# A change to a kernel

A Trainium2 kernel in raw Bass. Each change is traced through the code before it is run; then its result is given, and at the end why.

## The inputs

From the reference program:

~~~python
D_MODEL = 1024
BATCH = 1
SEQ = 256
DEPTH = 2
N_META = 16
BLOCK = 128
PAD = BLOCK - N_META
MLA_HEADS = 8
MLA_NOPE = 64
MLA_ROPE = 32
MLA_QK = MLA_NOPE + MLA_ROPE
MLA_V = 64
Q_LORA = 384
KV_LORA = 256
ROPE_BASE = 10000.0
FOX_HEADS = 8
FOX_DIM = 64
CONV_WIDTH = 3
D_FF = 4 * D_MODEL
EPS = 1e-6
NEG = -1e30
N_EVEN = (DEPTH + 1) // 2
N_ODD = DEPTH // 2
ATTN_SPLITS = (Q_LORA, KV_LORA, MLA_ROPE, FOX_HEADS * FOX_DIM, FOX_HEADS * FOX_DIM, FOX_HEADS * FOX_DIM, FOX_HEADS)
ATTN_IN = Q_LORA + KV_LORA + MLA_ROPE + 3 * FOX_HEADS * FOX_DIM + FOX_HEADS
MIX_OUT = MLA_HEADS * MLA_V + FOX_HEADS * FOX_DIM
N_MIXERS = 2
N_ATTN_LAYERS = (DEPTH + 1) // 2
N_MLSTM_LAYERS = DEPTH // 2
DA_HEADS = 8
DA_HEAD_DIM = 64
DA_V_DIM = 2 * DA_HEAD_DIM
DA_PROJ = 3 * DA_HEADS * 2 * DA_HEAD_DIM
Q_BLOCK = 128
REL_BUCKETS = 32
REL_MAX_DIST = 128
ML_HEADS = 4
ML_V_DIM = D_MODEL // ML_HEADS
ML_QK_DIM = ML_V_DIM // 2
ML_CHUNK = 64
CONV_WIDTH_2 = 4
D_FF_2 = 4 * D_MODEL
def setup_inputs(seed=0):
    out = dict(first_inputs(seed))
    for name, value in second_inputs(seed + 1).items():
        if name != "x":
            out[name + "_2"] = value
    return out
def setup_inputs(seed=0):
    import zlib
    import numpy as np
    out = dict(_drawn_inputs(seed))
    spreads = {}
    factors = {'g_mix': 3.331,
     'g_mlp': 3.057,
     'g_cq': 8.0,
     'g_ckv': 8.0,
     'g_q_mla': 8.0,
     'g_k_mla': 8.0,
     'g_q_fox': 8.0,
     'g_k_fox': 8.0,
     'b_forget': 64.0,
     'attn_lambda_q1_2': 200.0,
     'attn_lambda_k1_2': 3.395,
     'attn_lambda_q2_2': 23.208,
     'mlstm_norm_2': 13.216,
     'mlstm_b_i_2': 200.0,
     'mlstm_conv_b_2': 200.0,
     'mlstm_head_norm_2': 128.321,
     'rel_bias_2': 4.664,
     'attn_norm_2': 8.0,
     'attn_lambda_k2_2': 8.0,
     'attn_subln_2': 8.0,
     'mlp_norm_2': 8.0,
     'mlstm_conv_w_2': 4.613}
    for name, (base, spread) in spreads.items():
        noise = np.random.default_rng([zlib.crc32(name.encode()), seed]).standard_normal(out[name].shape)
        drawn = base * np.exp(spread * noise) if base else spread * noise
        out[name] = __import__('jax').numpy.asarray(drawn.astype(out[name].dtype))
    for name, factor in factors.items():
        out[name] = (out[name] * factor).astype(out[name].dtype)
    return out
~~~

## The kernel

This version passes the check below. Parts that the changes do not touch are left out, as marked.

~~~python
from contextlib import ExitStack
import concourse.bass as bass
from concourse import mybir
F32 = mybir.dt.float32
F32R = mybir.dt.float32r
ALU = mybir.AluOpType
ACT = mybir.ActivationFunctionType
P = 128
D = 1024
KB = D // P
N_META, SEQ = 16, 256
T = N_META + SEQ
# ... lines 13 to 19 left out
TQ = 96
NT = 3
HEADS = 8
NOPE, ROPE, QK, DV = 64, 32, 96, 64
Q_LORA, KV_LORA = 384, 256
CQB, CKVB = Q_LORA // P, KV_LORA // P
FOX = 64
# ... lines 27 to 29 left out
S = SEQ
TS = S // P
# ... lines 32 to 36 left out
RAW = 4
RING = 4
PSR = 4
MISC = 4
# ... lines 41 to 74 left out
def plan():
    blocks, groups, base = [], 0, {}
    def add(stage, kind, count, per_group):
        nonlocal groups
        base[stage] = (len(blocks), groups)
        for n in range(count):
            blocks.append((kind, groups + n // per_group, n % per_group))
        groups += -(-count // per_group)
    add("a_in", "std", 4, 2)
    add("a_flog", "flog", 1, 1)
    add("a_rest", "std", 14, 2)
# ... lines 86 to 90 left out
    add("up0", "std", FB, 2)
    add("dn0", "std", FB, 2)
    add("c_in", "std", 3 * KB, 2)
# ... lines 94 to 103 stand in the diff
    add("m_in", "std", 4, 2)
    add("m_gate", "gate", 1, 1)
    add("m_rest", "std", 20, 2)
    add("m_out", "std", KB, 2)
    add("up3", "std", FB, 2)
    add("dn3", "std", FB, 2)
    return blocks, base
# ... lines 111 to 121 left out
def build(nc, d, out):
    blocks, base = plan()
    n_blocks = len(blocks)
    B = {k: v[0] for k, v in base.items()}
    G = {k: v[1] for k, v in base.items()}
# ... lines 127 to 129 left out
    counts = [("a_in", 19), ("a_uk", 16), ("a_of", 8), ("a_om", 8), ("up0", 32), ("dn0", 8), ("c_in", 24),
              ("c_out", 8), ("up1", 32), ("dn1", 8), ("d_in", 24), ("d_out", 8), ("up2", 32), ("dn2", 8),
# ... lines 132 to 140 left out
            ("b", row_b["attn_norm_2"]), ("b", row_b["mlp_norm_2"]), ("b", row_b["mlstm_norm_2"]),
            ("b", row_b["mlp_norm_2"] + 8), ("b", row_b["final_norm_2"])]
    MLP = [HALOED, LAST, LAST, LAST]
# ... lines 144 to 150 stand in the diff
            return ctx.enter_context(nc.semaphore(name))
        PS = ctx.enter_context(nc.psum_tensor("PS", [P, 8, 512], F32))
        raw = [sb(f"raw{i}", [P, 2 * D]) for i in range(RAW)]
# ... lines 154 to 158 left out
        ident, ones = sb("ident", [P, P]), sb("ones", [P, P])
# ... lines 160 to 166 left out
        lam = sb("lam", [P, 12])
# ... lines 168 to 173 left out
        with ExitStack() as s:
# ... lines 175 to 177 left out
            lam_in, lam_tmp = sb("lam_in", [P, 4, DV], F32, s), sb("lam_tmp", [P, 2, DV], F32, s)
        with ExitStack() as s:
# ... lines 180 to 184 left out
            vtok, otok = sb("vtok", [TQ, NT, 2 * HEADS * DV], F32, s), sb("otok", [TQ, 2, NT, P], F32, s)
# ... lines 186 to 192 left out
        with ExitStack() as s:
            cg, gg = sb("cg", [P, KB, T - HALO], F32, s), sb("gg", [P, KB, T - HALO], F32, s)
            cy, cs = sb("cy", [P, KB, S], F32, s), sb("cs", [P, 2, S], F32, s)
# ... lines 196 to 206 stand in the diff
        with ExitStack() as s:
            mz = sb("mz", [P, 3 * KB * S], F32, s)
            mqk, mt1 = sb("mqk", [P, KB * S], F32, s), sb("mt1", [P, KB * S], F32, s)
# ... lines 210 to 218 left out
        names = """w_hi w_lo w_used psum_read const_in vec_in x_in lam_in_s rel_in rel_out mask_in rel_spread bias_in sel_in
# ... lines 220 to 224 left out
            d_rt d_rtok d_zero d_hi d_lo d_s d_max d_exp d_ratio d_first d_prob d_t d_pt d_o d_osq d_ss d_ln d_rs d_res lam_dot lam_exp lam_done
            ms_done mg_zero m_scaled mq_first mq_conv mq_conv_odd mq_odd_step mq_log mq_arg mq_exp mq_done ms_log ms_arg m_vt m_vtok mg_abs mg_ln mg_rows mg_t mg_u
            m_bc m_arg m_w m_causal m_s m_pr m_nd m_em m_abs m_dmax m_rden m_hn m_hsq m_ss m_ln m_rs m_out""".split()
        Z = {n: sem(n) for n in names}
        w_hi, w_lo, w_used, psum_read = Z["w_hi"], Z["w_lo"], Z["w_used"], Z["psum_read"]
        block = ctx.enter_context(nc.Block())
        def std(ap):
# ... lines 232 to 246 left out
        def part_view(buf, b):
            kind = blocks[b][0]
            r = buf[b % RING]
            if kind == "std":
                return std(r[:, :])
            if kind == "flog":
                return std(r[:, :])[:, :, 0:HEADS]
            if kind == "gate":
                return std(r[:, :])[:, :, 0:64].rearrange("p k (a c) -> p k a c", a=2)[:, :, :, 0:ML_HEADS]
# ... lines 256 to 261 left out
        def at(buf, n, tok):
            if isinstance(buf, tuple):
# ... lines 264 to 270 left out
            return hid2[:, n * 2 * count:(n + 1) * 2 * count].rearrange("p (a t) -> p a t", a=2)
        def d_map(buf, n, m):
# ... lines 273 to 278 stand in the diff
            which, col = GAIN[n]
            return (vec_a if which == "a" else vec_b)[:, bass.ds(k + col, 1)]
# ... lines 281 to 284 left out
        def f32(ap):
            return ap.bitcast(F32)
        def kpn(w):
            return w.rearrange("(k p) n -> p k n", p=P)
        def bank(stage, o):
            if stage == "d_in":
# ... lines 291 to 295 left out
        N_D = HEADS * TS
# ... lines 297 to 305 left out
        QK_LOG = (2, 4, 8, 10, 13, 14, 16, 17)
# ... lines 307 to 311 left out
        D_AT = (12, 16, 19, 22)
        G_AT = (15, 19)
# ... lines 314 to 318 left out
        LATENT = {13: 4, 15: 2, 16: 3, 17: 0, 18: 1}
        LATENT_SQ = (act_r[:, 0, :], act_r[:, 1, :], act_s[:, 0, :], act_s[:, 1, :], tmp[:, 0, :])
# ... lines 321 to 337 stand in the diff
            return j - (j > 4) - (j > 14)
        def z_mla(v):
# ... lines 340 to 342 left out
        def d_z(j):
            return (act_r, act_s)[j // 2 % 2][:, j % 2, 0:S]
        def d_zs(j):
            return (act_r, act_s)[j // 2 % 2][:, :, 0:S]
        def tiles_at(table, s):
            return [n for n, at_step in enumerate(table) if at_step == s]
# ... lines 349 to 353 left out
        def _(sp):
            def load(g, src, i=0, width=2 * P, kbs=KB):
                if g >= RAW:
                    sp.wait_ge(w_lo, i + (last_block[g - RAW] + 1))
                dst = raw[g % RAW][:, 0:kbs * width].rearrange("p (k c) -> p k c", k=kbs)
                sp.dma_start(dst, src).then_inc(raw_ready[g % RAW], 16)
# ... lines 360 to 408 left out
        def _(act):
            A = nc.scalar.activation
            def split_hi(b, i=0, per=8):
# ... lines 412 to 417 left out
                A(part_view(whi, b), raw_view(b), ACT.Copy).then_inc(w_hi, 1)
            def split_hi_half(b, half):
# ... lines 420 to 423 left out
                ins = A(half_view(part_view(whi, b), half), half_view(raw_view(b), half), ACT.Copy)
                if half:
                    ins.then_inc(w_hi, 1)
            def rms(idx, dst, width, count, done, upto):
                act.wait_ge(Z["norm_mm"], idx + 1)
                A(lnv[:, 0:count], PS[:, MISC, 0:count], ACT.Ln, bias=eps[:, 0:1], scale=1.0 / width).then_inc(Z["norm_ln"], 1)
                act.wait_ge(Z["norm_ln"], idx + 1)
                A(dst[:, 0:count], lnv[:, 0:count], ACT.Exp, scale=-0.5).then_inc(done, 1)
# ... lines 432 to 437 left out
            def residual(n, k, tok, ready, i=0):
# ... lines 439 to 441 left out
                if n < 8:
                    A(at(xh, kk, tok), at(h, kk, tok), ACT.Copy, scale=gain(n, kk)).then_inc(Z["x_hi"], 1)
# ... lines 444 to 492 left out
            for n, name in enumerate(("attn_lambda_q1_2", "attn_lambda_k1_2", "attn_lambda_q2_2", "attn_lambda_k2_2")):
                act.dma_start(lam_in[:, n, :], bass.AP(d[name].tensor, 0, [[0, P], [1, DV]])).then_inc(Z["lam_in_s"], 16)
# ... lines 495 to 501 left out
            A(lam[:, 2:4], lam[:, 0:2], ACT.Exp).then_inc(Z["lam_exp"], 1)
# ... lines 503 to 520 left out
            def head_rstd(u):
# ... lines 522 to 525 left out
                A(ars[:, u % 4, :], PS[:, MISC, 0:T], ACT.Ln, bias=eps[:, 0:1] if fox else 0.0,
                  scale=1.0 / FOX if fox else 1.0 / QK).then_inc(Z["hln"], 1)
                act.wait_ge(Z["hln"], u + 1)
                A(ars[:, u % 4, :], ars[:, u % 4, :], ACT.Exp, scale=-0.5).then_inc(Z["hrs"], 1)
# ... lines 530 to 540 left out
            for j in range(A_LEAD):
# ... lines 542 to 551 left out
                if j == 5:
                    act.wait_ge(Z["fg_abs"], 1)
                    A(fgate[:, 2, :], fgate[:, 1, :], ACT.Exp, scale=-1.0).then_inc(Z["fg_ln"], 1)
                    act.wait_ge(Z["fg_ln"], 1)
                    A(fgate[:, 2, :], fgate[:, 2, :], ACT.Ln, bias=1.0).then_inc(Z["fg_ln"], 1)
# ... lines 557 to 561 left out
            for n in range(-1, N_A + 3):
# ... lines 563 to 567 left out
                if n >= 8 and (n - 8) % (2 * NT) == 0:
                    p = (n - 8) // (2 * NT)
                    act.wait_ge(Z["a_ot"], p + 1)
                    A(at(yh, (p + 4) % 8, FULL), PS[:, SIDE, 0:T], ACT.Copy).then_inc(Z["y_hi"], 1)
# ... lines 572 to 579 left out
                if 2 <= n <= 12 and n % 2 == 0:
                    act.wait_ge(psum_read, j + 1)
                    if j in LATENT:
                        c = LATENT[j]
                        g = va("g_cq", c) if c < CQB else va("g_ckv", c - CQB)
                        A(at(ch, c, FULL), a_z(z_in(j))[:, 0:T], ACT.Copy, scale=g).then_inc(Z["c_hi"], 1)
# ... lines 586 to 588 left out
                if n == 10:
                    act.wait_ge(Z["c_row"], 2)
                    A(lnv[:, :], rstd2[:, :], ACT.Ln).then_inc(Z["c_ln"], 1)
                    act.wait_ge(Z["c_ln"], 1)
                    A(lnv[:, :], lnv[:, :], ACT.Exp, scale=-0.5).then_inc(Z["c_ln"], 1)
# ... lines 594 to 603 left out
            for j in range(3 * KB):
                f = j % KB
                split_hi(B["c_in"] + j + RING)
                if KB <= j < 2 * KB:
                    act.wait_ge(psum_read, O["c_in"] + j + 1)
                    A(cy[:, f, :], gg[:, f, 0:S], ACT.Copy, scale=va("conv_w", f)).then_inc(Z["cc_w0"], 1)
                if j >= 2 * KB:
                    act.wait_ge(Z["cs_ready"], f + 1)
                    A(at(yh, f, LAST), cs[:, f % 2, :], ACT.Copy).then_inc(Z["y_hi"], 1)
            out_proj("c_out", 3, LAST)
            mlp(1, LAST)
            act.wait_ge(w_used, B["d_in"])
# ... lines 616 to 619 left out
            def d_exp(n):
                act.wait_ge(Z["d_max"], n + 1)
                if n >= 2:
                    act.wait_ge(Z["d_prob"], n - 1)
                for m in range(2):
                    A(d_map(d_e, n, m), d_map(d_sm, n, m), ACT.Exp, scale=-1.0, bias=d_st[:, 1, 2 * n + m:2 * n + m + 1],
                      accum_out=d_st[:, 2, 2 * n + m:2 * n + m + 1]).then_inc(Z["d_exp"], 1)
            def d_weigh(n):
                act.wait_ge(Z["d_ratio"], n + 1)
                if n >= 2:
                    act.wait_ge(Z["d_t"], n - 1)
                A(d_a[:, n % 2, 0:P * (n % TS + 1)], d_map(d_e, n, 0), ACT.Copy, scale=d_st[:, 4, 2 * n:2 * n + 1]).then_inc(Z["d_first"], 1)
# ... lines 632 to 640 stand in the diff
                    act.wait_ge(Z["d_ss"], hd - 1)
                A(d_sq[:, hd % 2, :], PS[:, O_BANK[hd], 0:S], ACT.Square).then_inc(Z["d_osq"], 1)
            def d_rstd(hd):
                act.wait_ge(Z["d_ss"], hd + 1)
                if hd >= 2:
                    act.wait_ge(Z["d_res"], hd - 1)
# ... lines 647 to 652 stand in the diff
            for s in range(D_STEPS):
                for n in tiles_at(D_S_AT, s - 4):
                    d_prob_t(n)
                for hd in tiles_at(D_H_AT, s - 1):
                    d_square(hd)
                for hd in tiles_at(D_H_AT, s - 2):
                    d_rstd(hd)
                for hd in tiles_at(D_H_AT, s - 3):
                    d_y_hi(hd)
                if s < D_STEPS - 1:
                    split_hi(B["d_in"] + s + RING)
                for n in tiles_at(D_S_AT, s - 1):
                    d_exp(n)
                for n in tiles_at(D_S_AT, s - 2):
                    d_weigh(n)
                for z in tiles_at(D_QK_AT, s - 1):
                    act.wait_ge(psum_read, O["d_in"] + s)
                    which, hd = D_QK[z]
# ... lines 671 to 692 stand in the diff
            out_proj("d_out", 5, LAST)
            mlp(2, LAST)
            act.wait_ge(w_used, B["m_in"])
            act.dma_start(sel[:, :], d["c_sel"]).then_inc(Z["sel_in"], 16)
            norm(6, LAST)
            def log_sum(t, x, done, n):
                A(t, x, ACT.Abs).then_inc(done, 1)
                act.wait_ge(done, n + 1)
                A(t, t, ACT.Exp, scale=-1.0).then_inc(done, 1)
                act.wait_ge(done, n + 2)
                A(t, t, ACT.Ln, bias=1.0).then_inc(done, 1)
            def gate_exp(f):
                act.wait_ge(Z["ms_arg"], f + 1)
                A(zb(og, f), zb(og, f), ACT.Exp).then_inc(Z["ms_done"], 1)
# ... lines 707 to 711 left out
            def m_y_hi(hd):
                act.wait_ge(Z["m_out"], hd + 1)
                yv = y2.rearrange("p (k a t) -> p k a t", k=KB, a=2)[:, 2 * hd:2 * hd + 2, 0, N_META:T]
                A(yv, m_h[:, hd % 2, :, :], ACT.Copy).then_inc(Z["y_hi"], 1)
# ... lines 716 to 719 left out
            def m_weights(hd):
                act.wait_ge(Z["m_bc"], hd + 1)
                for t in range(TS):
                    act.wait_ge(Z["m_arg"], TS * hd + t + 1)
                    A(m_e[:, hd % 2, t, t * P:S], m_e[:, hd % 2, t, t * P:S], ACT.Exp).then_inc(Z["m_w"], 1)
                A(m_em[:, hd % 2, :], PS[:, 5, S:2 * S], ACT.Copy, scale=-1.0).then_inc(Z["m_em"], 1)
            def m_den_log(hd):
                r = hd % 2
                act.wait_ge(Z["m_nd"], 2 * hd + 1)
                A(m_d[:, r, :], PS[:, MISC, 0:S], ACT.Abs).then_inc(Z["m_abs"], 1)
                act.wait_ge(Z["m_abs"], 2 * hd + 1)
                A(m_d[:, r, :], m_d[:, r, :], ACT.Ln, bias=eps[:, 1:2]).then_inc(Z["m_abs"], 1)
            def m_den_exp(hd):
                r = hd % 2
                act.wait_ge(Z["m_dmax"], hd + 1)
                A(m_d[:, r, :], m_d[:, r, :], ACT.Exp, scale=-1.0).then_inc(Z["m_rden"], 1)
# ... lines 736 to 739 left out
            def m_rstd(hd):
                r = hd % 2
                act.wait_ge(Z["m_ss"], hd + 1)
                A(m_rs[:, r, :], PS[:, MISC, S:2 * S], ACT.Ln, bias=eps[:, 0:1], scale=1.0 / ML_V).then_inc(Z["m_ln"], 1)
                act.wait_ge(Z["m_ln"], hd + 1)
                A(m_rs[:, r, :], m_rs[:, r, :], ACT.Exp, scale=-0.5).then_inc(Z["m_rs"], 1)
            def qk_log(c):
                if c in QK_POOL:
                    act.wait_ge(Z["mq_conv_odd"], QK_POOL.index(c) + 1)
                else:
                    act.wait_ge(Z["mq_conv"], QK_DVE.index(c) + 1)
# ... lines 751 to 753 left out
            def qk_exp(c):
                f = M_Z[QK_AT[c]]
                act.wait_ge(Z["mq_arg"], c + 1)
                A(zb(mt1, f), zb(mt1, f), ACT.Exp).then_inc(Z["mq_exp"], 1)
            def conv_first(c):
                f = M_Z[QK_AT[c]]
                act.wait_ge(psum_read, O["m_in"] + QK_AT[c] + 1)
# ... lines 761 to 775 stand in the diff
                    act.wait_ge(Z["mg_ln"], 1)
                    A(mgate[:, 2, :], mgate[:, 2, :], ACT.Exp, scale=-1.0).then_inc(Z["mg_ln"], 1)
                    act.wait_ge(Z["mg_ln"], 2)
                    A(mgate[:, 2, :], mgate[:, 2, :], ACT.Ln, bias=1.0).then_inc(Z["mg_ln"], 1)
                split_hi(B["m_in"] + j + RING)
                if j - 1 in ROW_AT:
# ... lines 782 to 797 stand in the diff
            m_den_log(3)
# ... lines 799 to 809 stand in the diff
            out_proj("m_out", 7, LAST)
            mlp(3, LAST)
            norm(8, LAST)
            for a in range(TS):
                act.wait_ge(Z["out_t"], 2 * a + 1)
                A(x_tok[:, a, 0:512], PS[:, 2 * a, :], ACT.Copy).then_inc(Z["out_left"], 1)
        @block.vector
        def _(dve):
            V = nc.vector
            steps = [0]
            def step(ins):
                steps[0] += 1
                ins.then_inc(Z["dve_step"], 1)
# ... lines 823 to 827 left out
            def refine(idx, r, width, count):
                t, r = rstd2[:, 0:count], r[:, 0:count]
                stt(t, PS[:, MISC, 0:count], width * EPS, r, ALU.add, ALU.mult).then_inc(Z["norm_read"], 1)
# ... lines 831 to 839 left out
            def split_lo(b, i=0, per=8):
# ... lines 841 to 843 left out
                V.tensor_tensor(part_view(wlo, b), raw_view(b), f32(part_view(whi, b)), ALU.subtract).then_inc(w_lo, 1)
            def split_lo_half(b, half):
                dve.wait_ge(w_hi, b + 1)
                ins = V.tensor_tensor(half_view(part_view(wlo, b), half), half_view(raw_view(b), half),
                                      f32(half_view(part_view(whi, b), half)), ALU.subtract)
                if half:
                    ins.then_inc(w_lo, 1)
# ... lines 851 to 873 left out
            def mlp(m, tok):
                up, dn, c0 = f"up{m}", f"dn{m}", FB * m
                with dve.Fori(0, FB // 8) as i:
                    def hid_low(j):
                        dve.wait_ge(Z["hid_hi"], i * 8 + (c0 + j + 1))
                        dve.wait_ge(Z["hid_sq"], i * 8 + (2 + c0 + j + 1))
                        V.tensor_tensor(hid(hl, i * 8 + j, tok[1]), act_s[:, j % 2, 0:tok[1]],
                                        f32(hid(hh, i * 8 + j, tok[1])), ALU.subtract).then_inc(Z["hid_ready"], 1)
# ... lines 882 to 925 left out
            V.memset(ones[:, :], 1.0).then_inc(Z["const_set"], 1)
# ... lines 927 to 934 left out
            V.tensor_scalar(rel_rows[:, :], PS[0:HEADS, 2, 0:3 * P], float(DV) ** 0.5, None, ALU.mult).then_inc(Z["pro_ev"], 1)
# ... lines 936 to 946 left out
            for n in range(2):
                V.tensor_tensor_reduce(out=lam_tmp[:, n, :], in0=lam_in[:, 2 * n, :], in1=lam_in[:, 2 * n + 1, :], scale=1.0,
                                       scalar=0.0, op0=ALU.mult, op1=ALU.add, accum_out=lam[:, n:n + 1]).then_inc(Z["lam_dot"], 1)
# ... lines 950 to 957 left out
            def fox_norm(u):
# ... lines 959 to 961 left out
                for e in range(2):
                    half = slice(FOX * e, FOX * e + FOX)
                    ins = stt((aq, ak)[k][0:FOX, 2 * a + e, :], z[half, 0:T], gqs[half, 2 * k:2 * k + 1], ars[half, u % 4, :],
                              ALU.mult, ALU.mult)
                ins.then_inc(Z["hnorm"], 1)
# ... lines 967 to 987 left out
            def latent_low(j):
                c = LATENT[j]
                g = va("g_cq", c) if c < CQB else va("g_ckv", c - CQB)
                dve.wait_ge(Z["c_hi"], sorted(LATENT).index(j) + 1)
                stt(at(cl, c, FULL), a_z(z_in(j))[:, 0:T], g, f32(at(ch, c, FULL)), ALU.mult, ALU.subtract).then_inc(Z["c_lo"], 1)
# ... lines 993 to 1037 left out
            def a_turn(n):
# ... lines 1039 to 1043 left out
                dst = a_pT[:, n % 2, 0:(i + 1) * TQ].rearrange("p (k t) -> p k t", t=TQ)[:, :, 0:rows]
                V.tensor_copy(dst, src).then_inc(Z["a_pt"], 1)
            def a_scale(hd):
# ... lines 1047 to 1052 left out
                V.tensor_tensor(otok[:, p % 2, :, DV * (hd % 2):DV * (hd % 2) + DV],
                                PS[0:TQ, A_O_BANK, 0:NT * DV].rearrange("p (i c) -> p i c", i=NT),
                                a_st[:, 3, part].unsqueeze(2).broadcast_to((TQ, NT, DV)), ALU.mult).then_inc(Z["a_on"], 1)
# ... lines 1056 to 1066 left out
            for n in range(-1, N_A + 3):
# ... lines 1068 to 1118 left out
                if n >= 8 and (n - 8) % (2 * NT) == 0:
# ... lines 1120 to 1122 left out
                    V.tensor_tensor(at(yl, bl, FULL), PS[:, SIDE, 0:T], f32(at(yh, bl, FULL)), ALU.subtract).then_inc(Z["y_ready"], 1)
# ... lines 1124 to 1143 left out
            for j in range(3 * KB):
# ... lines 1145 to 1157 left out
                else:
# ... lines 1159 to 1166 left out
                    V.tensor_tensor(at(yl, f, LAST), cs[:, f % 2, :], f32(at(yh, f, LAST)), ALU.subtract).then_inc(Z["y_ready"], 1)
            out_proj("c_out", 3, LAST)
            dve.wait_ge(Z["lam_exp"], 1)
            step(V.tensor_tensor(lam[:, 4:5], lam[:, 3:4], lam[:, 2:3], ALU.subtract))
            step(V.tensor_scalar(lam[:, 5:6], lam[:, 4:5], LAMBDA_INIT, None, ALU.subtract))
            step(stt(lam[:, 8:9], lam[:, 5:6], -1.0, lam[:, 5:6], ALU.mult, ALU.max))
            step(V.tensor_scalar(lam[:, 8:9], lam[:, 8:9], 1.0, None, ALU.max))
            step(V.reciprocal(lam[:, 9:10], lam[:, 8:9]))
            step(mul(lam[:, 10:11], lam[:, 5:6], lam[:, 9:10]))
            step(mul(lam[:, 11:12], lam[:, 9:10], lam[:, 9:10]))
            V.tensor_scalar(lam[:, 7:8], lam[:, 11:12], EPS, 1e-37, ALU.mult, ALU.max).then_inc(Z["lam_done"], 1)
            step(V.tensor_scalar(lam[:, 6:7], vb("attn_subln_2"), 1.0 - LAMBDA_INIT, None, ALU.mult))
            mlp(1, LAST)
            norm(4, LAST)
            dve.wait_ge(w_used, B["d_in"])
            def d_max(n):
                i = n % TS
                w = P * (i + 1)
                dve.wait_ge(Z["d_s"], n + 1)
# ... lines 1186 to 1192 stand in the diff
            def d_ratio(n):
                pair = slice(2 * n, 2 * n + 2)
                dve.wait_ge(Z["d_exp"], 2 * n + 2)
                step(V.reciprocal(d_st[:, 3, pair], d_st[:, 2, pair]))
                mul(d_st[:, 4, pair], d_st[:, 3, pair], lam[:, 9:11]).then_inc(Z["d_ratio"], 1)
            def d_prob(n):
                w = P * (n % TS + 1)
                dve.wait_ge(Z["d_ratio"], n + 1)
                dve.wait_ge(Z["d_first"], n + 1)
# ... lines 1202 to 1208 stand in the diff
                    .then_inc(Z["d_res"], 1)
            def d_y_low(hd):
                dve.wait_ge(Z["y_hi"], 16 + hd + 1)
                V.tensor_tensor(at(yl, hd, LAST), d_o[:, hd % 2, :], f32(at(yh, hd, LAST)), ALU.subtract).then_inc(Z["y_ready"], 1)
            def d_read_values(p):
                dve.wait_ge(w_used, B["d_in"] + D_V_AT[p] + 1)
                if p == 0:
                    dve.wait_ge(Z["d_rtok"], 1)
                for a in range(TS):
                    V.tensor_scalar(dvt[:, a, p * 2 * P:(p + 1) * 2 * P], PS[:, bank("d_in", D_V_AT[p] - 1 + a), 0:S], d_rt[:, a:a + 1],
                                    None, ALU.mult).then_inc(psum_read, 1)
            def d_lows(z):
                which, hd = D_QK[z]
                zs = d_zs(z)
                if which == "q":
                    q = slice((hd - 1) * S, (hd + 1) * S)
# ... lines 1225 to 1239 stand in the diff
                    dve.wait_ge(Z["bias_in"], 16)
# ... lines 1241 to 1246 stand in the diff
                    if z >= 4:
                        dve.wait_ge(Z["d_lo"], z - 3)
                    dve.wait_ge(w_used, B["d_in"] + s + 1)
                    mul(d_z(z), PS[:, bank("d_in", s), 0:S], rstd[:, 0:S]).then_inc(psum_read, 1)
                for p in tiles_at(D_V_AT, s):
                    d_read_values(p)
                if s < D_STEPS - 1:
                    split_lo(B["d_in"] + s + RING)
                for z in tiles_at(D_QK_AT, s - 1):
# ... lines 1256 to 1272 stand in the diff
            mlp(2, LAST)
            norm(6, LAST)
            dve.wait_ge(w_used, B["m_in"])
# ... lines 1276 to 1302 left out
            def m_scale(hd):
                r = hd % 2
                dve.wait_ge(Z["m_rs"], hd + 1)
                dve.wait_ge(Z["m_hsq"], hd + 1)
                for a in range(2):
                    ins = stt(m_h[:, r, a, :], m_h[:, r, a, :], vb("mlstm_head_norm_2", 2 * hd + a), m_rs[:, r, :], ALU.mult, ALU.mult)
                ins.then_inc(Z["m_scaled"], 1)
# ... lines 1310 to 1315 left out
            def m_y_low(hd):
                dve.wait_ge(Z["y_hi"], 24 + hd + 1)
                yv = [y2.rearrange("p (k a t) -> p k a t", k=KB, a=2)[:, 2 * hd:2 * hd + 2, a, N_META:T] for a in (1, 0)]
                V.tensor_tensor(yv[0], m_h[:, hd % 2, :, :], f32(yv[1]), ALU.subtract).then_inc(Z["y_ready"], 1)
            def gate_arg(f):
                dve.wait_ge(Z["ms_log"], 3 * f + 3)
                stt(zb(og, f), zb(og, f), 0.0, act_r[:, f % 2, 0:S], ALU.min, ALU.subtract).then_inc(Z["ms_arg"], 1)
            def qk_arg(c):
                f = M_Z[QK_AT[c]]
                dve.wait_ge(Z["mq_log"], 3 * c + 3)
                stt(zb(mt1, f), zb(mqk, f), 0.0, act_s[:, c % 2, 0:S], ALU.min, ALU.subtract).then_inc(Z["mq_arg"], 1)
# ... lines 1327 to 1334 left out
            def m_gate_rows():
                step(V.tensor_scalar(mgate[:, 3, :], mgate[:, 1, :], vb("mlstm_b_f_2", 0, 0, ML_HEADS), 0.0, ALU.add, ALU.min))
                dve.wait_ge(Z["mg_ln"], 3)
                step(V.tensor_tensor(mgate[:, 3, :], mgate[:, 3, :], mgate[:, 2, :], ALU.subtract))
                dve.wait_ge(Z["mg_zero"], 1)
                step(V.tensor_tensor_scan(mgate[:, 4, :], mgate[:, 3, :], mgate[:, 8, :], 0.0, ALU.add, ALU.add))
                step(stt(mgate[:, 5, :], mgate[:, 0, :], vb("mlstm_b_i_2", 0, 0, ML_HEADS), mgate[:, 4, :], ALU.add, ALU.subtract))
# ... lines 1342 to 1345 left out
            def conv_rest(u):
# ... lines 1347 to 1351 left out
                for back in (1, 2, 3):
                    ins = stt(acc_f[:, back:], z_f[:, 0:S - back], vb("mlstm_conv_w_2", (3 - back) * KB + f), acc_f[:, back:],
                              ALU.mult, ALU.add)
                    if back < 3:
                        step(ins)
# ... lines 1357 to 1364 stand in the diff
                    dve.wait_ge(Z["mg_u"], 1)
                if j - 1 in ROW_AT:
                    m_args(ROW_AT.index(j - 1))
                if j - 1 in S_AT:
                    m_products(S_AT.index(j - 1))
                if j - 1 in D_AT:
                    m_divide(D_AT.index(j - 1))
                if j - 3 in D_AT:
                    m_scale(D_AT.index(j - 3))
                if j - 1 in O_AT:
                    gate_arg(O_AT.index(j - 1))
# ... lines 1376 to 1382 left out
                if j in CONV_AT:
                    conv_rest(CONV_AT.index(j))
                if j - 1 in QK_LOG:
# ... lines 1386 to 1391 stand in the diff
            split_lo(B["m_in"] + 22 + RING)
            gate_arg(5)
            m_divide(3)
# ... lines 1395 to 1405 stand in the diff
            out_proj("m_out", 7, LAST)
            mlp(3, LAST)
# ... lines 1408 to 1415 left out
        def _(pool):
            Gp = nc.gpsimd
            def sums(n, count, loop=False):
# ... lines 1419 to 1421 left out
                def add(k, i=0):
                    if n in (3, 5, 7) and k < KB - 1:
                        pool.wait_ge(w_used, B[("c_out", "d_out", "m_out")[n // 2 - 1]] + k + 2)
                        pool.wait_ge(Z["x_ready"], 8 * n + k + 1)
                    elif n in (2, 4, 6) and k < 3:
                        pool.wait_ge(w_used, i * 16 + (B[f"dn{n // 2 - 1}"] + (8, 15, 16)[k]))
                    pool.wait_ge(Z["sq_ready"], i * 4 + (8 * n + k + 1))
                    pool.wait_ge(Z["acc_ready"], i * 4 + (9 * n + k + 1))
                    Gp.tensor_tensor(acc[:, 0:count], acc[:, 0:count], sq[:, k % 2, 0:count], ALU.add).then_inc(Z["acc_ready"], 1)
# ... lines 1431 to 1479 left out
            for m in (1, 2, 3):
# ... lines 1481 to 1484 left out
                if m == 1:
                    pool.wait_ge(w_used, B["d_in"])
# ... lines 1487 to 1527 left out
        def _(pe):
            mm = nc.tensor.matmul
# ... lines 1530 to 1560 left out
            def norm(n, count, src=None):
# ... lines 1562 to 1567 left out
                mm(PS[:, MISC, 0:count], ones[:, :], acc[:, 0:count], start=True, stop=True).then_inc(Z["norm_mm"], 1)
# ... lines 1569 to 1605 left out
            mm(PS[0:HEADS, 2, 0:3 * P], rel[:, :], onehot[:, :], start=True, stop=True).then_inc(Z["pro_t"], 1)
# ... lines 1607 to 1745 left out
            for n in range(N_A + 2):
# ... lines 1747 to 1756 left out
                if n == 5:
                    pe.wait_ge(Z["c_sq"], 2)
                    pe.wait_ge(Z["hln"], HEADS)
                    mm(PS[:, MISC, 0:T], ones[NOPE:QK, :], kpe[NOPE:QK, 2, :], start=True, stop=True).then_inc(Z["c_sum"], 1)
# ... lines 1761 to 1793 left out
            def d_values_in(j):
# ... lines 1795 to 1797 left out
                for a in range(TS):
                    rows = (N_META + a * P, P)
                    dst = PS[:, bank("d_in", j - half + a), 0:S]
                    if half == 0:
                        free_bank("d_in", j + a)
                    for kk in range(KB // 2):
# ... lines 1804 to 1806 left out
                        mm(dst, at(xh, k, rows), w_h, start=first, stop=False)
                        mm(dst, at(xh, k, rows), w_l, start=False, stop=False)
                        last = mm(dst, at(xl, k, rows), w_h, start=False, stop=final)
                last.then_inc(w_used, 1)
            def d_rstd_tokens():
                pe.wait_ge(psum_read, O["d_in"] + 1)
                pe.wait_ge(Z["norm_read"], 4 + 1)
                for a in range(TS):
                    last = mm(PS[:, MISC, a:a + 1], rstd[0:1, a * P:(a + 1) * P], ident[0:1, 0:1], start=True, stop=True)
                last.then_inc(Z["d_rt"], 1)
            def d_scores(n):
                hd, i = n // TS, n % TS
                w = P * (i + 1)
                if n == 0:
# ... lines 1821 to 1833 stand in the diff
                    pe.wait_ge(Z["d_pt"], n)
                for k in range(n % TS + 1):
                    last = nc.tensor.transpose(PS[:, D_T_BANK, k * P:(k + 1) * P], d_a[:, n % 2, k * P:(k + 1) * P], ident[:, :])
                last.then_inc(Z["d_t"], 1)
            def d_output(n):
                hd, i = n // TS, n % TS
# ... lines 1840 to 1854 stand in the diff
                if hd >= 1:
                    pe.wait_ge(Z["d_ln"], hd)
# ... lines 1857 to 1862 stand in the diff
                    free_bank("d_out", j)
                    pe.wait_ge(w_lo, b + 1)
                    if j == 3:
                        pe.wait_ge(Z["d_res"], HEADS)
                for k in ks:
                    pe.wait_ge(Z["y_ready"], 16 + k + 1)
                    last = paired(b, k, at(yh, k, LAST), both(yh, k, LAST), PS[:, bank("d_out", j), :], k == 0, k == KB - 1)
                if ks[-1] == KB - 1:
                    last.then_inc(w_used, 1)
            for s in range(D_STEPS):
                if s in D_QK_AT:
                    linear("d_in", s, xh, xl, LAST, x_blocks(4) if s == 0 else None)
# ... lines 1875 to 1880 left out
                for n in tiles_at(D_O_AT, s):
                    d_output(n)
                for n in tiles_at(D_S_AT, s):
                    d_scores(n)
                for hd in tiles_at(D_H_AT, s - 1):
                    d_squares(hd)
# ... lines 1887 to 1906 stand in the diff
                d_out(j, range(KB))
            mlp(2, LAST)
            def m_value_tiles(hd):
# ... lines 1910 to 1917 left out
            def m_rows(hd):
# ... lines 1919 to 1923 left out
                for half, row in ((0, 9), (1, 7)):
                    last = mm(PS[:, 5, half * S:(half + 1) * S], sel[:, hd * P:(hd + 1) * P], mgate[:, row, :], start=True, stop=True)
# ... lines 1926 to 2036 left out
~~~

## The check

Each version is built for the chip and then run in the instruction-level simulator with its race detector on. The run must end, and the outputs must be finite and agree with the reference within bounds. A version can fail by a data race, a semaphore race, a deadlock, NaN or inf, wrong values, a read of memory that it has not written, or a refusal by the build. The simulator fills memory that was never written with NaN and refuses most reads of bytes that still belong to an earlier tile.

## Change 1, to the kernel above

~~~diff
--- before.py
+++ after.py
@@ -94,10 +94,8 @@
     add("c_out", "std", KB, 2)
     add("up1", "std", FB, 2)
     add("dn1", "std", FB, 2)
-    add("d_in", "std", 4, 2)
-    add("d_v0", "tok", 2, 2)
-    add("d_qk", "std", 12, 2)
-    add("d_v1", "tok", 6, 2)
+    add("d_in", "std", 16, 2)
+    add("d_v", "tok", 8, 2)
     add("d_out", "std", KB, 2)
     add("up2", "std", FB, 2)
     add("dn2", "std", FB, 2)
@@ -144,7 +142,7 @@
     UPW = [d["w_mlp_up"][0], d["w_mlp_up"][1], d["mlp_w1_2"][0], d["mlp_w1_2"][1]]
     DNW = [d["w_mlp_down"][0], d["w_mlp_down"][1], d["mlp_w2_2"][0], d["mlp_w2_2"][1]]
     with ExitStack() as ctx:
-        D_PT = 8
+        D_KEYS = 6
         def sb(name, shape, dt=F32, at=ctx):
             return at.enter_context(nc.sbuf_tensor(name, shape, dt))
         def sem(name):
@@ -196,11 +194,11 @@
         with ExitStack() as s:
             d_rt = sb("d_rt", [P, TS], F32, s)
             dqh, dql = sb("dqh", [P, KB * S], F32R, s), sb("dql", [P, KB * S], F32R, s)
-            dkh, dkl = sb("dkh", [P, KB, 2, S], F32R, s), sb("dkl", [P, KB, 2, S], F32R, s)
+            dkh, dkl = sb("dkh", [P, D_KEYS, 2, S], F32R, s), sb("dkl", [P, D_KEYS, 2, S], F32R, s)
             dvt = sb("dvt", [P, TS, D], F32, s)
             dbias = sb("dbias", [P, HEADS, S], F32, s)
             d_sm, d_e = sb("d_sm", [P, 3 * S], F32, s), sb("d_e", [P, 3 * S], F32, s)
-            d_a, d_pT = sb("d_a", [P, 2, S], F32, s), sb("d_pT", [P, D_PT, S], F32, s)
+            d_a, d_pT = sb("d_a", [P, 2, S], F32, s), sb("d_pT", [P, HEADS * 3 * P], F32, s)
             d_st = sb("d_st", [P, 5, 2 * HEADS * TS], F32, s)
             d_sq = tmp[:, :, 0:S]
             d_rs, d_o = sb("d_rs", [P, 2, S], F32, s), sb("d_o", [P, 2, S], F32, s)
@@ -273,6 +271,12 @@
             i = n % TS
             w = P * (i + 1)
             return buf[:, i * S + m * w:i * S + (m + 1) * w]
+        def d_tile_t(n, k=None):
+            i = n % TS
+            base = (n // TS * 3 + i) * P
+            return d_pT[:, base:base + P * (i + 1)] if k is None else d_pT[:, base + k * P:base + (k + 1) * P]
+        def d_score_bank(n):
+            return 7 if n < 12 and n % 2 else 5
         def zb(buf, n):
             return buf[:, bass.ds(n * S, S)]
         def gain(n, k):
@@ -321,17 +325,17 @@
         N_MLA = 2 * HEADS
         V_PE = {0: 2, 2: 3, 21: 4, 23: 5, 27: 6, 33: 7}
         USED = {2 * j - 25: j for j in range(13, 19)} | {14 + 2 * u: 19 + u for u in range(HEADS)} | {32 + 4 * u: 27 + u for u in range(4)}
-        D_COLS = ((0, 0), (1, 0), (2, 0), (0, 1), (1, 1), (0, 2), (1, 2), (0, 3), (1, 3), (2, 1), (2, 2), (2, 3))
+        D_COLS = ((0, 0), (1, 0), (0, 1), (1, 1), (0, 2), (1, 2), (0, 3), (1, 3), (2, 0), (2, 1), (2, 2), (2, 3))
         D_QK = (("q", 0), ("q", 1), ("k", 0), ("k", 1), ("q", 2), ("q", 3), ("k", 2), ("k", 3),
                 ("q", 4), ("q", 5), ("k", 4), ("k", 5), ("q", 6), ("q", 7), ("k", 6), ("k", 7))
-        D_QK_AT = (0, 1, 2, 3, 6, 7, 8, 9, 10, 11, 12, 13, 14, 15, 16, 17)
-        D_V_AT = (5, 19, 21, 23)
-        D_S_AT = (5, 6, 7, 8, 11, 12, 13, 14, 15, 16, 17, 18, 19, 20, 21, 22)
-        D_O_AT = (9, 10, 11, 12, 20, 20, 21, 21, 22, 22, 23, 23)
+        D_QK_AT = tuple(range(2 * KB))
+        D_V_AT = (17, 19, 21, 23)
+        D_S_AT = tuple(range(5, 5 + N_D))
+        D_O_AT = (18, 18, 19, 19, 20, 20, 21, 21, 22, 22, 23, 23)
         D_H_AT = D_O_AT[1::2]
         D_STEPS = 3 * KB
-        D_S_BANK, D_T_BANK = 5, 3
-        O_BANK = (6, 7, 6, 7, 6, 7, 5, 3)
+        D_T_BANK = 3
+        O_BANK = (6, 7, 6, 7, 5, 6, 7, 3)
         def a_z(e):
             return az[:, e % N_Z, :]
         def z_in(j):
@@ -632,9 +636,7 @@
             def d_prob_t(n):
                 w = P * (n % TS + 1)
                 act.wait_ge(Z["d_t"], n + 1)
-                if n >= D_PT:
-                    act.wait_ge(Z["d_o"], n - D_PT + 1)
-                A(d_pT[:, n % D_PT, 0:w], PS[:, D_T_BANK, 0:w], ACT.Copy).then_inc(Z["d_pt"], 1)
+                A(d_tile_t(n), PS[:, D_T_BANK, 0:w], ACT.Copy).then_inc(Z["d_pt"], 1)
             def d_square(hd):
                 act.wait_ge(Z["d_o"], 2 * hd + 2)
                 if hd >= 2:
@@ -647,6 +649,13 @@
                 A(d_rs[:, hd % 2, :], PS[:, MISC, 0:S], ACT.Ln, bias=lam[:, 7:8], scale=1.0 / P).then_inc(Z["d_ln"], 1)
                 act.wait_ge(Z["d_ln"], hd + 1)
                 A(d_rs[:, hd % 2, :], d_rs[:, hd % 2, :], ACT.Exp, scale=-0.5).then_inc(Z["d_rs"], 1)
+            def d_rstd_last():
+                act.wait_ge(Z["d_ss"], HEADS - 1)
+                act.wait_ge(Z["d_res"], HEADS - 2)
+                A(d_rs[:, :, :], PS[:, MISC, :].rearrange("p (a s) -> p a s", a=2), ACT.Ln, bias=lam[:, 7:8], scale=1.0 / P)\
+                    .then_inc(Z["d_ln"], 1)
+                act.wait_ge(Z["d_ln"], HEADS - 1)
+                A(d_rs[:, :, :], d_rs[:, :, :], ACT.Exp, scale=-0.5).then_inc(Z["d_rs"], 1)
             def d_y_hi(hd):
                 act.wait_ge(Z["d_res"], hd + 1)
                 A(at(yh, hd, LAST), d_o[:, hd % 2, :], ACT.Copy).then_inc(Z["y_hi"], 1)
@@ -671,22 +680,20 @@
                     if which == "q":
                         A(zb(dqh, hd), d_z(z), ACT.Copy).then_inc(Z["d_hi"], 1)
                     else:
-                        A(dkh[0:DV, hd, 0, :], d_z(z)[0:DV, :], ACT.Copy)
-                        A(dkh[DV:P, hd, 1, :], d_z(z)[DV:P, :], ACT.Copy).then_inc(Z["d_hi"], 1)
-            d_prob_t(13)
-            d_weigh(15)
+                        if hd >= D_KEYS:
+                            act.wait_ge(Z["d_s"], TS * (hd - D_KEYS + 1))
+                        A(dkh[0:DV, hd % D_KEYS, 0, :], d_z(z)[0:DV, :], ACT.Copy)
+                        A(dkh[DV:P, hd % D_KEYS, 1, :], d_z(z)[DV:P, :], ACT.Copy).then_inc(Z["d_hi"], 1)
+            d_prob_t(15)
+            d_square(5)
             d_rstd(4)
-            d_square(5)
-            d_prob_t(14)
             d_y_hi(3)
-            d_prob_t(15)
             d_square(6)
+            d_square(7)
             d_rstd(5)
             d_y_hi(4)
-            d_square(7)
-            d_rstd(6)
             d_y_hi(5)
-            d_rstd(7)
+            d_rstd_last()
             d_y_hi(6)
             d_y_hi(7)
             split_hi(B["d_in"] + D_STEPS - 1 + RING)
@@ -761,15 +768,11 @@
                 A(zb(mqk, f), zb(mz, f), ACT.Identity, bias=vb("mlstm_conv_b_2", f), scale=vb("mlstm_conv_w_2", 3 * KB + f))\
                     .then_inc(Z["mq_first"], 1)
             for j in range(M_LAST):
-                if j - 1 in G_AT:
-                    m_y_hi(G_AT.index(j - 1))
                 if j - 1 in V_AT:
                     m_value_copy(V_AT.index(j - 1))
                 if j - 1 in D_AT:
                     m_den_log(D_AT.index(j - 1))
                     m_den_exp(D_AT.index(j - 1))
-                if j - 3 in D_AT:
-                    m_rstd(D_AT.index(j - 3))
                 if j == M_GATE + 2:
                     act.wait_ge(psum_read, O["m_in"] + M_GATE + 1)
                     A(mgate[:, 2, :], mgate[:, 1, :], ACT.Abs, bias=vb("mlstm_b_f_2", 0, 0, ML_HEADS)).then_inc(Z["mg_ln"], 1)
@@ -782,16 +785,19 @@
                     m_weights(ROW_AT.index(j - 1))
                 if j in CONV_AT:
                     conv_first(QK_DVE[CONV_AT.index(j)])
+                if j - 2 in QK_LOG:
+                    qk_exp(QK_LOG.index(j - 2))
+                if j - 1 in G_AT:
+                    m_y_hi(G_AT.index(j - 1))
                 if j in QK_LOG:
                     qk_log(QK_LOG.index(j))
-                if j - 2 in QK_LOG:
-                    qk_exp(QK_LOG.index(j - 2))
                 if j - 1 in O_AT:
                     gate_exp(O_AT.index(j - 1))
+                if j - 2 in D_AT:
+                    m_rstd(D_AT.index(j - 2))
                 if j in O_AT:
                     gate_log(O_AT.index(j), j)
             m_value_copy(3)
-            m_rstd(2)
             split_hi(B["m_in"] + 22 + RING)
             gate_exp(4)
             gate_log(5, 22)
@@ -799,11 +805,11 @@
             gate_exp(5)
             m_den_exp(3)
             split_hi(B["m_in"] + 23 + RING)
+            m_y_hi(2)
             gate_log(6, 23)
-            m_y_hi(2)
+            m_rstd(3)
             gate_log(7, 24)
             gate_exp(6)
-            m_rstd(3)
             gate_exp(7)
             split_hi(B["m_in"] + 24 + RING)
             m_y_hi(3)
@@ -1186,7 +1192,7 @@
                 if n >= 2:
                     dve.wait_ge(Z["d_exp"], 2 * (n - 1))
                 for m in range(2):
-                    ins = V.tensor_tensor_reduce(out=d_map(d_sm, n, m), in0=PS[:, D_S_BANK, m * w:m * w + w],
+                    ins = V.tensor_tensor_reduce(out=d_map(d_sm, n, m), in0=PS[:, d_score_bank(n), m * w:m * w + w],
                                                  in1=dbias[:, n // TS, S - w:S], scale=-float(DV) ** -0.5, scalar=-3 * NEG,
                                                  op0=ALU.add, op1=ALU.min, accum_out=d_st[:, 1, 2 * n + m:2 * n + m + 1])
                 ins.then_inc(Z["d_max"], 1)
@@ -1202,7 +1208,7 @@
                 stt(d_a[:, n % 2, 0:w], d_map(d_e, n, 1), d_st[:, 4, 2 * n + 1:2 * n + 2], d_a[:, n % 2, 0:w],
                     ALU.mult, ALU.add).then_inc(Z["d_prob"], 1)
             def d_scale(hd):
-                dve.wait_ge(Z["d_rs"], hd + 1)
+                dve.wait_ge(Z["d_rs"], min(hd + 1, HEADS - 1))
                 if hd >= 2:
                     dve.wait_ge(Z["y_ready"], 16 + hd - 1)
                 stt(d_o[:, hd % 2, :], PS[:, O_BANK[hd], 0:S], lam[:, 6:7], d_rs[:, hd % 2, :], ALU.mult, ALU.mult)\
@@ -1225,15 +1231,13 @@
                     V.tensor_tensor(dql[:, q].rearrange("p (f s) -> p f s", f=2), zs[:, :, :],
                                     f32(dqh[:, q]).rearrange("p (f s) -> p f s", f=2), ALU.subtract).then_inc(Z["d_lo"], 2)
                 else:
-                    V.tensor_tensor(dkl[0:DV, hd - 1:hd + 1, 0, :], zs[0:DV, :, :], f32(dkh[0:DV, hd - 1:hd + 1, 0, :]), ALU.subtract)
-                    V.tensor_tensor(dkl[DV:P, hd - 1:hd + 1, 1, :], zs[DV:P, :, :], f32(dkh[DV:P, hd - 1:hd + 1, 1, :]), ALU.subtract)\
-                        .then_inc(Z["d_lo"], 2)
+                    ks = slice((hd - 1) % D_KEYS, (hd - 1) % D_KEYS + 2)
+                    V.tensor_tensor(dkl[0:DV, ks, 0, :], zs[0:DV, :, :], f32(dkh[0:DV, ks, 0, :]), ALU.subtract)
+                    V.tensor_tensor(dkl[DV:P, ks, 1, :], zs[DV:P, :, :], f32(dkh[DV:P, ks, 1, :]), ALU.subtract).then_inc(Z["d_lo"], 2)
             for s in range(D_STEPS):
                 if s == 3:
                     dve.wait_ge(Z["d_rt"], 1)
                     V.tensor_copy(d_rt[:, :], PS[:, MISC, 0:TS]).then_inc(Z["d_rtok"], 1)
-                for hd in tiles_at(D_H_AT, s - 2):
-                    d_scale(hd)
                 for n in tiles_at(D_S_AT, s - 3):
                     d_prob(n)
                 for n in tiles_at(D_S_AT, s - 1):
@@ -1241,6 +1245,8 @@
                     d_max(n)
                 for n in tiles_at(D_S_AT, s - 2):
                     d_ratio(n)
+                for hd in tiles_at(D_H_AT, s - 2):
+                    d_scale(hd)
                 for hd in tiles_at(D_H_AT, s - 3):
                     d_y_low(hd)
                 for z in tiles_at(D_QK_AT, s):
@@ -1256,17 +1262,14 @@
                     if z % 2:
                         dve.wait_ge(Z["d_hi"], z + 1)
                         d_lows(z)
-            d_ratio(15)
-            d_prob(14)
-            d_prob(15)
+            d_scale(4)
             d_y_low(3)
-            d_scale(4)
+            d_scale(5)
             d_y_low(4)
-            d_scale(5)
+            d_scale(6)
             d_y_low(5)
-            d_scale(6)
+            d_scale(7)
             d_y_low(6)
-            d_scale(7)
             d_y_low(7)
             split_lo(B["d_in"] + D_STEPS - 1 + RING)
             out_proj("d_out", 5, LAST)
@@ -1357,8 +1360,6 @@
                     else:
                         ins.then_inc(Z["mq_conv"], 1)
             for j in range(M_LAST):
-                if j - 1 in G_AT:
-                    m_y_low(G_AT.index(j - 1))
                 if j == ROW_AT[0] + 1:
                     dve.wait_ge(Z["mg_t"], 1)
                     V.tensor_copy(m_u[:, :, :].rearrange("p a c -> p (a c)"), PS[:, MISC, 0:TS * ML_HEADS]).then_inc(Z["mg_u"], 1)
@@ -1386,6 +1387,8 @@
                     qk_arg(QK_LOG.index(j - 1))
                 if j in G_AT:
                     m_gated(G_AT.index(j))
+                if j - 1 in G_AT:
+                    m_y_low(G_AT.index(j - 1))
             m_scale(2)
             gate_arg(4)
             m_read(22)
@@ -1395,11 +1398,11 @@
             m_read(23)
             m_gated(2)
             split_lo(B["m_in"] + 23 + RING)
-            gate_arg(6)
             m_y_low(2)
             m_read(24)
+            gate_arg(6)
+            m_scale(3)
             gate_arg(7)
-            m_scale(3)
             m_gated(3)
             m_y_low(3)
             split_lo(B["m_in"] + 24 + RING)
@@ -1821,13 +1824,13 @@
                     pe.wait_ge(Z["d_zero"], 4)
                 if i == 0:
                     pe.wait_ge(Z["d_lo"], 4 * (hd // 2) + 4)
-                if n >= 1:
-                    pe.wait_ge(Z["d_max"], n)
+                if n >= 2:
+                    pe.wait_ge(Z["d_max"], n if n >= 13 else n - 1)
                 q = slice(hd * S + i * P, hd * S + (i + 1) * P)
-                dst = PS[:, D_S_BANK, 0:2 * w].rearrange("p (m s) -> p m s", m=2)
-                mm(dst, dqh[:, q], dkh[:, hd, :, 0:w], start=True, stop=False)
-                mm(dst, dqh[:, q], dkl[:, hd, :, 0:w], start=False, stop=False)
-                mm(dst, dql[:, q], dkh[:, hd, :, 0:w], start=False, stop=True).then_inc(Z["d_s"], 1)
+                dst = PS[:, d_score_bank(n), 0:2 * w].rearrange("p (m s) -> p m s", m=2)
+                mm(dst, dqh[:, q], dkh[:, hd % D_KEYS, :, 0:w], start=True, stop=False)
+                mm(dst, dqh[:, q], dkl[:, hd % D_KEYS, :, 0:w], start=False, stop=False)
+                mm(dst, dql[:, q], dkh[:, hd % D_KEYS, :, 0:w], start=False, stop=True).then_inc(Z["d_s"], 1)
             def d_transpose(n):
                 pe.wait_ge(Z["d_prob"], n + 1)
                 if n >= 1:
@@ -1840,15 +1843,19 @@
                 pe.wait_ge(Z["d_pt"], n + 1)
                 if i == 0:
                     pe.wait_ge(psum_read, O["d_in"] + D_V_AT[hd // 2] + 1)
-                    if 2 <= hd < 6:
+                    if hd == 1:
+                        pe.wait_ge(Z["d_max"], 12)
+                    elif hd in (2, 3):
                         pe.wait_ge(Z["d_res"], hd - 1)
-                    elif hd == 6:
+                    elif hd == 4:
                         pe.wait_ge(Z["d_max"], N_D)
+                    elif hd in (5, 6):
+                        pe.wait_ge(Z["d_res"], hd - 2)
                     elif hd == 7:
                         pe.wait_ge(Z["d_pt"], N_D)
                 for k in range(i + 1):
                     last = mm(PS[:, O_BANK[hd], i * P:(i + 1) * P], dvt[:, k, hd * P:(hd + 1) * P],
-                              d_pT[:, n % D_PT, k * P:(k + 1) * P], start=(k == 0), stop=(k == i))
+                              d_tile_t(n, k), start=(k == 0), stop=(k == i))
                 last.then_inc(Z["d_o"], 1)
             def d_squares(hd):
                 pe.wait_ge(Z["d_osq"], hd + 1)
@@ -1857,6 +1864,10 @@
                 else:
                     pe.wait_ge(Z["d_rtok"], 1)
                 mm(PS[:, MISC, 0:S], ones[:, :], d_sq[:, hd % 2, :], start=True, stop=True).then_inc(Z["d_ss"], 1)
+            def d_squares_last():
+                pe.wait_ge(Z["d_osq"], HEADS)
+                pe.wait_ge(Z["d_ln"], HEADS - 2)
+                mm(PS[:, MISC, :].rearrange("p (a s) -> p a s", a=2), ones[:, :], d_sq[:, :, :], start=True, stop=True).then_inc(Z["d_ss"], 1)
             def d_out(j, ks):
                 b = B["d_out"] + j
                 if ks[0] == 0:
@@ -1887,20 +1898,14 @@
                 for n in tiles_at(D_S_AT, s - 3):
                     d_transpose(n)
             d_out(0, range(3))
-            d_transpose(14)
-            d_transpose(15)
-            d_out(1, range(3))
-            for n in range(12, 15):
+            for n in range(12, N_D):
                 d_output(n)
             d_squares(5)
+            d_out(1, range(3))
             for j in range(2):
                 d_out(j, range(3, 4))
-            d_output(15)
-            d_squares(6)
-            for j in range(2):
-                d_out(j, range(4, 5))
-            d_squares(7)
-            for k in range(5, KB):
+            d_squares_last()
+            for k in range(4, KB):
                 for j in range(2):
                     d_out(j, range(k, k + 1))
             for j in range(2, KB):
~~~

### Trace

1. Hunks in order.
 - `plan()`: d_in becomes 16 std then 8 tok blocks.
 - `D_KEYS = 6` replaces `D_PT`; `dkh`/`dkl` shrink to 6 heads; `d_pT` becomes `HEADS * 3 * P`.
 - New `d_tile_t`, `d_score_bank` (banks 5 and 7).
 - Tables `D_COLS`, `D_QK_AT`, `D_V_AT`, `D_S_AT`, `D_O_AT`, `O_BANK`.
 - ACT: `d_prob_t` loses a `d_o` wait; `d_rstd_last`; key writes modulo 6 with a `d_s` wait; tail reordered; m-phase `m_y_hi`, `qk_exp`, `m_rstd` moved.
 - DVE: `d_max` bank, `d_scale` wait, `d_lows` slots, `d_scale` moved, tail, `m_y_low`, m tail.
 - PE: `d_scores`, `d_output` waits, `d_squares_last` on MISC, tail.

2. Do blocks and columns agree? The plan gives 8 groups of std and 4 of tok. `D_COLS` lists q0 k0 q1 k1 q2 k2 q3 k3, then four v. `D_QK` is q0 q1 k0 k1 and so on, two per group, at steps 0..15. Values take steps 16..23, with `D_V_AT` on the odd ones, as in the old pairs (4,5),(18,19). 24 blocks match `("d_in", 24)`. The load loop itself is left out.

3. Space: `dkh` and `dkl` each lose 2·2·256·4 = 4 KiB per partition. `d_pT` goes from 8·256·4 = 8 KiB to 3072·4 = 12 KiB. The net is 4 KiB less.

4. Does `d_tile_t` overlap? Head 0: i=0 columns 0..127, i=1 columns 128..383. Head 7: i=1 ends at (21+1)·128+256 = 3072. All tiles are distinct, so the dropped wait `Z["d_o"], n - D_PT + 1` guarded a reuse that no longer exists.

5. Can key slots be overwritten while read? Head 6 goes to slot 0 and waits `d_s >= 2`, after n=0,1, the only scores of head 0. Head 7 goes to slot 1 and waits `d_s >= 4`. DVE writes `dkl[.., 0:2, ..]` for hd=7 after `d_hi >= 16`, which follows both ACT waits. Pairs 1, 3, 5 give slices 0:2, 2:4, 4:6. The zero halves of slots 0 and 1 are not written by the key copies. Head 6 scores (n=12, step 17) wait `d_lo >= 16`, reached at DVE step 16.

6. Score banks. n=2 waits `d_max >= 1` (n=0, bank 5); n=3 waits 2 (n=1, bank 7); n=11 waits 10 (n=9). n=12 uses bank 5, last held by n=10, and waits 11. From n=13 all are bank 5 and wait n, so n=13 waits for n=12's read. The skill's PSUM page makes same-bank concurrency an error even at disjoint columns; up to n=12 DVE reads one bank while PE fills the other, and from n=13 PE waits for the read, so no pair meets.

7. Output banks 6,7,6,7,5,6,7,3.
 - hd 1 enters bank 7 after `d_max >= 12`, covering n=11, the last score there.
 - hd 2 and 3 wait `d_res` 1 and 2, for heads 0 and 1.
 - hd 4 enters bank 5 after `d_max >= 16`.
 - hd 5 waits 3 (head 2, bank 6); hd 6 waits 4 (head 3, bank 7).
 - hd 7 enters bank 3 after `d_pt >= 16`, all transposes copied out.

 `d_res` follows ACT's square through d_osq, d_ss and d_rs, so that read is covered too. `j == 3` of d_out still waits `d_res >= HEADS`.

8. Coverage of table indices. Scores run at steps 5..20, maxima 6..21, ratios 7..22, probs 8..23, transposes 8..23. `d_prob_t` runs at n+9, so only n=15 falls outside, and it is called explicitly. Outputs 0..11 run in the loop, 12..15 after it. Squares for heads 0..4 are in the loop, 5 explicit, 6 and 7 joint. DVE scales 0..3 and lows 0..2 are in the loop; 4..7 and 3..7 follow.

9. Do in-loop waits form a cycle? Step 20: PE output n=4 waits `d_res >= 1`. DVE `d_scale(0)` now stands after `d_max(14)` and `d_ratio(13)`. `d_max(14)` needs score 14, issued by PE at step 19; ratio 13 needs ACT exp at step 19. rstd(0) at ACT step 20 needs squares(0) from PE step 19. Step 21 repeats this with score 15 from step 20. For n=13 at step 18, `d_max(12)` at DVE step 18 needs score 12 from step 17. Values for hd 0 need `psum_read` O+18, given at DVE step 17. No cycle.

10. The tail. PE: d_out(0, 0..2) needs y_low(2) at DVE step 23; outputs 12, 13 need `d_res >= 4`, from scale(3) at step 23; 14, 15 need `d_prob_t(15)`, first on ACT. squares(5) needs square(5) and rstd(4), both without later PE needs. ACT square(7) waits d_o 16 and d_ss 6; PE reaches both. d_out with k=3 needs y_low(3), after y_hi(3), after scale(3). `d_squares_last` waits d_osq 8 and d_ln 6, given by rstd(5). `d_rstd_last` comes after y_hi(5), which needs `d_res >= 6` from scale(5); scale(5) needs d_rs 6 and y_ready 20. Then d_rs reaches 7; scale(6) and scale(7) both wait min(hd+1, 7) = 7. The cycle is absent.

11. Is `d_rstd_last` racing on `d_rs`? It overwrites both slots after `d_res >= 6`, so scales 4 and 5 have read them. `d_o` slots: scale(6) waits y_ready 21, y_low(4), itself after y_hi(4); scale(7) waits 22. The joint product is 2·256 = 512 fp32, one full MISC bank, legal by the PSUM one-bank rule; the old MISC read ends at d_ln 6. `d_sq` is a view of `tmp`, indexed only by hd % 2; its declaration is left out.

12. m phase. M_LAST is 22, since the old explicit `m_rstd(2)` was 19+3. Now 19+2 = 21 is in the loop and the explicit call is removed, so each head has one rstd. `m_rs` slot 0 for head 2: m_ss 3 follows divide(2) at DVE step 20, after m_scale(0) at step 15. Could the earlier wait on m_ss deadlock? Divide(2) is at step 20, before it; the PE position of that sum is left out, and nothing printed makes it depend on ACT's later gate_log or value copy.

13. Moved y copies: `m_y_hi(0)` at ACT step 16 needs m_gated(0) at DVE step 15; `m_y_low(0)` ends DVE step 16. divide(2) reuses the slot at step 20. Tail: ACT split_hi(23), m_y_hi(2), gate_log(6), m_rstd(3); DVE m_gated(2), split_lo(23), m_y_low(2), m_read(24), gate_arg(6), m_scale(3), gate_arg(7). Each wait points backward. qk_exp before qk_log at j=10 needs qk_arg(2) at DVE step 9, already issued.

14. Weighing: no printed fault remains. The riskiest new access is score bank 7 being taken over by head 1's output, closed by `pe.wait_ge(Z["d_max"], 12)`; the joint rstd is closed by `Z["d_res"], HEADS - 2`. The residual risk is the unseen PE order in the m phase. The forecast is a pass.

Verdict before the run: it passes the check (chance of passing: 82 in 100).

### Result

The version passed the check.

## Why change 1 passed

A near version deadlocked:

~~~text
DeadlockException: Deadlock detected!
simulate(): machine quiescent with 42 timeline(s) still parked — deadlock:
  core 0 I-12691: parked on SemWait { wait: SyncWait { sync_type: semaphore, id: 136, ant_name: Some("y_ready"), wait_mode: sem_ge_imm, wait_value: Some(22), wait_reg: None }, receive_overhead_ns: 29 }
  core 0 I-15006: parked on SemWait { wait: SyncWait { sync_type: semaphore, id: 105, ant_name: Some("w_lo"), wait_mode: sem_ge_reg, wait_value: None, wait_reg: Some("SP_tmp_407") }, receive_overhead_ns: 0 }
[cut]
~~~

From that version to this one:

~~~diff
--- before.py
+++ after.py
@@ -693,6 +693,6 @@
             d_rstd(5)
             d_y_hi(4)
+            d_y_hi(5)
             d_rstd_last()
-            d_y_hi(5)
             d_y_hi(6)
             d_y_hi(7)
@@ -1268,6 +1268,6 @@
             d_y_low(4)
             d_scale(6)
+            d_y_low(5)
             d_scale(7)
-            d_y_low(5)
             d_y_low(6)
             d_y_low(7)
~~~

The place most easily broken is the DVE tail. `d_scale(hd)` waits `dve.wait_ge(Z["y_ready"], 16 + hd - 1)`, so `d_scale(7)` needs `y_ready` at 22. The 22nd increment comes from `d_y_low(5)`, which runs on the same DVE queue. `d_o[:, hd % 2, :]` holds two heads, so slot 1 may be rewritten for head 7 only after head 5's low part is read. This version prints `d_scale(6)`, then `d_y_low(5)`, then `d_scale(7)`, so the increment precedes the wait.

The near version issued `d_scale(7)` ahead of `d_y_low(5)`. The DVE queue then waited for an increment that stood behind it. The message shows `I-12691` parked on `y_ready` with `wait_value: Some(22)`, the value that `d_scale(7)` waits for on DVE; `d_out` with `k` at 5 waits for the same value on PE, so the line may show either, and both wait for `d_y_low(5)`. The other instruction shown, on `w_lo`, is likely a consequence: `split_lo(B["d_in"] + D_STEPS - 1 + RING)` stands after the blocked tail. The rule comes from the code, and the message agrees; the Trainium skill's PSUM page also calls the VectorE queue strict FIFO. A chip run of the near version was not run.

The trace in hindsight. The forecast was right. Step 11's "indexed only by hd % 2" is too narrow, since `d_squares_last` reads both slots through `d_sq[:, :, :]`, after `d_osq` at 8. Step 11 came closest: "scale(7) waits 22" is the right value, but it did not go on to name `d_y_low(5)` as the source and its place before `d_scale(7)` on DVE. Step 10 settled other waits of the tail, then closed with "The cycle is absent" without that pair. Step 14 named bank 7 as riskiest, a different place. Steps 2, 11, 12 and 13 rested partly on left-out lines: the loads, the declaration of `tmp`, the PE order of the m phase, and the bodies of `m_divide` and `m_gated`. Steps 6 and 7 did not examine the left-out `bank("d_in", ...)` against banks 5, 6 and 7. The pass settles these for the simulator only.

To carry over. When reordering calls in an unrolled tail over a two-slot buffer, compute each wait's value, name the call that makes that increment, and check that it is not later on the same engine's in-order queue.
